# A change to a kernel

A Trainium2 kernel in raw Bass for eight cores. Each change is traced through the code before it is run; then its result is given, and at the end why.

## The inputs

From the reference program:

~~~python
D_MODEL = 1024
BATCH = 32
SEQ = 2048
DEPTH = 1
HEAD_DIM = 64
ROPE_THETA = 10000.0
BAND_BLOCK = 128
A_Q_HEADS = 8
A_KV_HEADS = 2
A_REP = A_Q_HEADS // A_KV_HEADS
A_WINDOW = 128
B_Q_HEADS = 8
B_KV_HEADS = 2
B_REP = B_Q_HEADS // B_KV_HEADS
CMP_BLOCK = 32
CMP_STRIDE = 16
CMP_HIDDEN = 256
SLC_BLOCK = 64
SLC_TOP_N = 16
B_WINDOW = 512
FFN_HIDDEN = ((-(-8 * D_MODEL // 3) + 255) // 256) * 256
ALPHA = (2 * DEPTH) ** 0.25
BETA = (8 * DEPTH) ** -0.25
LN_EPS = 1e-5
NEG = -1e30
BIG = 1e9
A_Q = A_Q_HEADS * HEAD_DIM
A_KV = A_KV_HEADS * HEAD_DIM
B_Q = B_Q_HEADS * HEAD_DIM
B_KV = B_KV_HEADS * HEAD_DIM
N_NSA_GATES = 3 * B_Q_HEADS
SPLIT_SIZES = (A_Q, A_KV, A_KV, B_Q, B_KV, B_KV, B_KV, B_KV, B_KV, B_KV, N_NSA_GATES, 2 * D_MODEL)
D_IN = A_Q + 2 * A_KV + B_Q + 6 * B_KV + N_NSA_GATES + 2 * D_MODEL
kernel_name = "hybrid_swa_sink_nsa_gated_deepnorm"
def setup_inputs(seed: int = 0) -> dict:
    key = jax.random.key(seed)
    ks = jax.random.split(key, 24)
    L = DEPTH
    def nrm(k, shape, scale):
        return jax.random.normal(k, shape, jnp.float32) * scale
    fan_c = CMP_BLOCK * HEAD_DIM
    return {
        "x": nrm(ks[0], (BATCH, SEQ, D_MODEL), 1.0),
        "w_in": nrm(ks[1], (L, D_MODEL, D_IN), D_MODEL ** -0.5),
        "sinks": nrm(ks[2], (L, A_Q_HEADS), 0.5),
        "cmp_pe_k": nrm(ks[3], (L, CMP_BLOCK, HEAD_DIM), 0.1),
        "cmp_w1_k": nrm(ks[4], (L, fan_c, CMP_HIDDEN), fan_c ** -0.5),
        "cmp_b1_k": nrm(ks[5], (L, CMP_HIDDEN), 0.01),
        "cmp_w2_k": nrm(ks[6], (L, CMP_HIDDEN, HEAD_DIM), CMP_HIDDEN ** -0.5),
        "cmp_pe_v": nrm(ks[7], (L, CMP_BLOCK, HEAD_DIM), 0.1),
        "cmp_w1_v": nrm(ks[8], (L, fan_c, CMP_HIDDEN), fan_c ** -0.5),
        "cmp_b1_v": nrm(ks[9], (L, CMP_HIDDEN), 0.01),
        "cmp_w2_v": nrm(ks[10], (L, CMP_HIDDEN, HEAD_DIM), CMP_HIDDEN ** -0.5),
        "w_proj_a": nrm(ks[11], (L, A_Q, D_MODEL), A_Q ** -0.5),
        "w_proj_b": nrm(ks[12], (L, B_Q, D_MODEL), B_Q ** -0.5),
        "w_out": nrm(ks[13], (L, D_MODEL, D_MODEL), BETA * D_MODEL ** -0.5),
        "ln1_g": 1.0 + nrm(ks[14], (L, D_MODEL), 0.01),
        "ln1_b": nrm(ks[15], (L, D_MODEL), 0.01),
        "w_gate": nrm(ks[16], (L, D_MODEL, FFN_HIDDEN), D_MODEL ** -0.5),
        "w_up": nrm(ks[17], (L, D_MODEL, FFN_HIDDEN), D_MODEL ** -0.5),
        "w_down": nrm(ks[18], (L, FFN_HIDDEN, D_MODEL), BETA * FFN_HIDDEN ** -0.5),
        "ln2_g": 1.0 + nrm(ks[19], (L, D_MODEL), 0.01),
        "ln2_b": nrm(ks[20], (L, D_MODEL), 0.01),
    }
~~~

## The kernel

This version passes the check below. Parts that the changes do not touch are left out, as marked.

~~~python
import numpy as np
from contextlib import ExitStack
import concourse.bass as bass
import concourse.mybir as mybir
from concourse.bass_utils import run_bass_kernel_spmd
F32 = mybir.dt.float32
BF16 = mybir.dt.bfloat16
AF = mybir.ActivationFunctionType
ALU = mybir.AluOpType
D = 1024
S = 2048
NT = 16
# ... lines 13 to 52 left out
    for qt in range(16):
# ... lines 54 to 63 left out
    tt = (np.arange(8, NT)[None, :, None] * 128 + np.arange(128)[:, None, None])
# ... lines 65 to 117 left out
    for kv in ("k", "v"):
# ... lines 119 to 130 left out
W_KC, W_VC, W_K1, W_KW, W_QA, W_QB, W_GM, W_P, W_G, W_U = 0, 1, 2, 4, 5, 9, 13, 29, 37, 59
# ... lines 132 to 164 left out
M_PT = 163520
# ... lines 166 to 169 left out
M_OT = 178176
# ... lines 171 to 175 left out
        self.handle = handle
# ... lines 177 to 179 left out
    def mark(self, *key, by=1):
        self.n += by
        self.marks[key] = self.n
        return by
    def at(self, *key):
        if self.known is None:
            return 0
        return self.known[key]
class Engine:
# ... lines 189 to 191 left out
    def wait_ge(self, sem, value):
        if value > self.passed.get(id(sem), 0):
            self.q.wait_ge(sem.handle, value)
            self.passed[id(sem)] = value
def bf(ap):
    return ap.bitcast(BF16)
def block_units(c, g):
    q0 = 4 * c
    units = [("c", g, q0, 0)]
    for qt in range(q0, q0 + 4):
        units += [("a", g, qt, kt) for kt in (qt - 1, qt) if kt >= 0]
    for qt in range(q0, q0 + 4):
# ... lines 204 to 206 left out
        own = [kt for kt in range(lo, qt) if kt != qt - 4]
        units += [("w", g, qt, kt) for kt in own]
        if qt >= 4:
            units.append(("w", g, qt, qt - 4))
        units.append(("w", g, qt, qt))
        units += [("s", g, qt, kt) for kt in range(qt + 1)]
    return units
class Plan:
    RINGS = {"z": 2, "t": 3, "o": 4, "row": 3, "hb": 2}
    def __init__(self):
        self.pe = []
        self.table = {"act": [], "dve": [], "pool": [], "sp": []}
        self.bank = {}
        self.before = {}
# ... lines 221 to 226 stand in the diff
        self.t_user = []
        self.row_user = []
        self.rset, self.set_of, self.o_of, self.z_of = [], {}, {}, {}
        self.done = {}
# ... lines 231 to 236 left out
        self.solo = True
        self.ptr = 0
# ... lines 239 to 241 left out
        self.y_ready = 0.0
# ... lines 243 to 249 left out
    def push(self, eng, t, *step):
        self.table[eng].append((t, 0, step))
        if eng == "act":
            self.act_t += 0.65
    def take(self, ring, ready):
        i = self.count[ring]
        self.count[ring] += 1
        return i, max(ready, self.rel.get((ring, i - self.RINGS[ring]), 0.0))
    def claim(self, item, b):
        self.bank[item] = b
        if self.user[b] is None:
            self.first[b] = item
            self.before.setdefault(item, [])
# ... lines 263 to 280 stand in the diff
        self.w_first.append(block not in self.w_seen)
        self.w_seen.setdefault(block, j)
        self.w_last.append(items[-1])
        for it in items:
            self.w_of.setdefault(it, []).append(j)
    def kv(self, kv, tc):
        it = ("kv", kv, tc)
        e = self.dense(it, 1.75)
# ... lines 289 to 292 left out
    def half(self, n, h, st):
        tj, st = self.take("t", st)
        self.t_user.append(("ro", n, h))
        self.push("dve", st, "rope", n, h, tj)
        d = st + (1.45 if self.rset[n][0] != "kw" else 1.6)
# ... lines 298 to 306 left out
    def rope_set(self, kind, k, tc):
        n = len(self.rset)
# ... lines 309 to 316 stand in the diff
            for h in range(2):
                zi, sz = self.take("z", ends[h] + 0.2)
                self.z_of[n, h] = zi
                self.push("act", sz, "zq", n, h, zi)
                self.push("sp", sz + 0.85, "qd", n, h, zi)
                self.rel["z", zi] = sz + 3.6
                st = max(st, sz + 0.75)
        d = self.half(n, 0, st)
        self.free(a, d)
        if kind != "kw":
# ... lines 327 to 338 stand in the diff
        self.push("dve", e + 0.1, "cb", kv, hc)
        st = max(e + 0.4, self.rel.get(("gel", hc), 0.0))
        self.push("act", st, "gx", kv, hc)
        self.free(it, st + 0.5)
        self.push("dve", st + 0.5, "gel", kv, hc)
        self.push("act", st + 1.7, "gs", kv, hc)
        self.push("dve", st + 2.3, "h1", kv, hc)
        self.rel["gel", hc] = st + 2.8
    def comp_out(self):
        e = self.dense(("kcmp",), 0.4, self.rel["gel", 1])
        self.push("act", e + 0.2, "kcmp")
        self.free(("kcmp",), e + 4.2)
        for g in range(2):
            e = self.dense(("cva", g), 0.3)
            self.push("dve", e + 0.2, "cva", g)
            self.free(("cva", g), e + 0.6)
    def merge(self, c, fc):
        for x in sorted(self.later):
            if x[1][0] == "otr" and x[1][3] // 4 <= c:
                self.later.remove(x)
                self.transpose(*x)
        self.use(W_GM + fc, [("g", c, fc, 0)])
        self.use(W_P + fc, [("p", c, fc, 0), ("p", c, fc, 1)])
        self.use(W_GM + 8 + fc, [("g", c, fc, 1)])
        tj, ready = self.take("t", 0.0)
# ... lines 364 to 377 stand in the diff
    def row(self, what, tt, t):
        ri, rs = self.take("row", max(0.0, t - 12.0))
        self.row_user.append((what, tt))
# ... lines 381 to 389 left out
    def c2(self, tt):
# ... lines 391 to 400 stand in the diff
        self.push("sp", t, "hst", tt, ri)
# ... lines 402 to 407 stand in the diff
        self.rel["hb", self.h_slot[tt]] = e
# ... lines 409 to 414 stand in the diff
        for tc in range(2):
            g, u = ("gu", p, hc, tc, 0), ("gu", p, hc, tc, 1)
            e = self.dense(g, 1.75, self.hT_at if hc == 0 else 0.0)
# ... lines 418 to 420 left out
            e = self.dense(u, 1.75)
# ... lines 422 to 426 left out
    def down(self, tt):
        ri, ready = self.row("hrow", tt, self.t)
        for ch in range(2):
            it = ("dn", tt, ch)
            e = self.dense(it, 4.8, self.act_ready - 4.0)
# ... lines 432 to 434 left out
        t = self.norm(2, tt, ri, sd + 0.9)
# ... lines 436 to 453 stand in the diff
        for u in self.pairs[i]:
            kind, g, qt, kt = u
            if kind == "s" and qt >= 8 or kind == "w" and (kt == qt or kt == qt - 4) and qt >= 8:
                if ("aug", g, qt) not in self.done:
                    self.emit_until(("aug", g, qt))
                after = max(after, self.aug_ready[g, qt])
            dur += 0.3 if kt == qt or kind == "a" else 0.23
        it = ("S", i)
        a = 2 * (i % 2)
# ... lines 463 to 469 stand in the diff
            if kind == "c":
# ... lines 471 to 474 left out
            elif kt == qt and kind in "as":
                self.stage_free["b" if kind == "s" else "a", qt % 2] = t0 + dur + 0.1
                if kind == "a" and qt % 4 < 2:
                    self.push("dve", t0 + dur + 0.2, "stA", g, qt + 2)
        self.t = t0 + dur
        self.done[it] = self.t
        st = max(self.t + 0.15, self.act_t)
        self.table["act"].append((st, 0, ("exp", i)))
        self.act_t = st + 1.05
        self.exp_end[i] = st + 1.05
        self.drained[a] = self.drained[a + 1] = st + 1.05
    def value_product(self, i):
# ... lines 487 to 489 left out
        for u in self.pairs[i]:
            kind, g, qt, kt = u
# ... lines 492 to 494 left out
            if kt == k0:
                self.run += 1
# ... lines 497 to 503 stand in the diff
            kind, g, qt, kt = u
            if kind != "c" and kt != qt:
# ... lines 506 to 508 left out
            if kind == "a":
                self.push("dve", t, "da", g, qt)
                self.drained[b] = t + 1.2
                self.later.append((t + 1.4, ("otr", "a", g, qt)))
            elif kind == "c":
                self.push("dve", t, "dc", g, qt)
                self.drained[b] = t + (1.5 if qt < 8 else 2.6)
                if qt >= 8:
                    self.later.append((t + 5.0, ("aug", g, qt)))
            else:
                self.push("dve", t, "db", g, qt, kind)
                self.drained[b] = t + 1.2
# ... lines 521 to 529 left out
        while item not in self.done:
# ... lines 531 to 541 left out
    def make(self):
# ... lines 543 to 545 left out
        self.solo, self.ptr = False, 0
        n0 = 0
        for c in range(4):
            for g in range(2):
# ... lines 550 to 565 stand in the diff
        n = len(self.pairs)
        self.value_product(n - 2)
        self.value_product(n - 1)
        while self.later:
            x = min(self.later)
# ... lines 571 to 627 stand in the diff
        T = self.T = self.t
        for b in range(8):
            self.before[self.first[b]].append((-1, self.user[b]))
        n = len(self.w_block)
        for j in range(n):
            t = self.done[self.w_last[j - 6]] - (T if j < 6 else 0.0)
            self.table["sp"].append((t + 0.1, 0, ("w", j)))
            self.table["pool"].append((t + 0.1, 0, ("w", j)))
            if self.w_first[j]:
                self.table["sp"].append((t + 6.0, 0, ("ws", j)))
        for c in range(4):
            t = self.done["gu", c // 2, NHC - 1, 1, 1] - T + 0.2 + 0.1 * c
            self.table["pool"].append((t, 0, ("xT", c)))
        ends = {}
        for n, (kind, k, tc) in enumerate(self.rset):
# ... lines 643 to 648 left out
        for n, (kind, k, tc) in enumerate(self.rset):
# ... lines 650 to 663 left out
        t = self.done["c2", 15, 1]
# ... lines 665 to 667 left out
        for eng, rows in self.table.items():
            out = []
            for i, (t, d, step) in enumerate(rows):
# ... lines 671 to 674 left out
                out.append((t, i, d, step))
            self.table[eng] = [(d, step) for t, i, d, step in sorted(out, key=lambda r: r[:2])]
    @staticmethod
# ... lines 678 to 684 stand in the diff
        "a_const", "a_z", "a_kc", "a_v", "a_gx", "a_gs", "a_kcmp", "a_exp", "a_tg", "a_hbf", "a_hT", "a_silu",
# ... lines 686 to 707 left out
        self.plan = Plan()
# ... lines 709 to 712 left out
    def at(self, name, off, shape, dt):
        return self.nc.alloc_sbuf_tensor_at(name, list(shape), dt, offset=self.base + off)
# ... lines 715 to 746 left out
    def place(self):
        at = self.at
# ... lines 749 to 759 left out
        self.tt = [at("t%d" % i, M_T + 4096 * i, [128, 2, 512], F32) for i in range(3)]
# ... lines 761 to 763 left out
        self.Ksl = at("Ksl", M_KS, [128, 2, S], BF16)
        self.Kwa = at("Kwa", M_KW, [128, 2, S], BF16)
        self.V = at("V", M_V, [128, 6, NT, 65], BF16)
        self.gates = at("gates", M_G, [128, NT, 24], F32)
# ... lines 768 to 774 stand in the diff
        self.acc = [at("acc%d" % i, M_ACC + 1024 * i, [128, 256], F32) for i in range(2)]
# ... lines 776 to 782 stand in the diff
        self.w1 = [at("w1k", M_WOUT, [128, 16, 256], BF16), at("w1v", M_WOUT + 8192, [128, 16, 256], BF16)]
# ... lines 784 to 786 left out
        for sq in range(-1, self.nseq + 1):
# ... lines 788 to 790 left out
    def back(self, sq, i, n, ring):
        q, r = divmod(sq * n + i - ring, n)
        return (q, r) if q >= 0 else None
    def slot(self, sq, i, n, ring):
        return (sq * n + i) % ring
# ... lines 796 to 809 left out
    def pe_bank_free(self, pe, sq, item):
        s = self.sems
        for d, it in self.plan.before[item]:
            q = sq + d
            if q < 0:
                continue
            k = it[0]
            if k == "kv":
                pe.wait_ge(s["a_kc"], s["a_kc"].at(q, it[1], it[2]))
            elif k == "r":
                pe.wait_ge(s["v_t"], s["v_t"].at(q, it[1], 0 if self.plan.rset[it[1]][0] == "kw" else 1))
            elif k == "v":
                pe.wait_ge(s["a_v"], s["a_v"].at(q, it[1]))
            elif k == "c1":
                pe.wait_ge(s["a_gx"], s["a_gx"].at(q, it[1], it[2]))
            elif k == "kcmp":
                pe.wait_ge(s["a_kcmp"], s["a_kcmp"].at(q))
            elif k == "cva":
                pe.wait_ge(s["v_cva"], s["v_cva"].at(q, it[1]))
            elif k == "g":
                pe.wait_ge(s["a_tg"], s["a_tg"].at(q, it[1], it[2], it[3]))
            elif k == "p":
                pe.wait_ge(s["v_tm"], s["v_tm"].at(q, it[1], it[2], it[3]))
            elif k == "c2":
                pe.wait_ge(s["v_pre"], s["v_pre"].at(q, 1, it[1], it[2]))
            elif k == "dn":
                pe.wait_ge(s["v_pre"], s["v_pre"].at(q, 2, it[1], it[2]))
            elif k == "htr":
                pe.wait_ge(s["a_hT"], s["a_hT"].at(q, it[1]))
            elif k in ("otr", "aug"):
                pe.wait_ge(s["v_tr"], s["v_tr"].at(q, it))
            elif k == "S":
                pe.wait_ge(s["a_exp"], s["a_exp"].at(q, it[1]))
            elif k == "gu" and it[4] == 0:
                pe.wait_ge(s["a_silu"], s["a_silu"].at(q, it[1], it[2], it[3]))
            elif k == "gu":
                pe.wait_ge(s["v_act"], s["v_act"].at(q, it[1], it[2], it[3]))
            elif it[1] == "a":
                pe.wait_ge(s["v_otok"], s["v_otok"].at(q, it[2], it[3]))
            elif it[1] == "c":
                pe.wait_ge(s["v_acc"], s["v_acc"].at(q, it[2], it[3]))
            else:
                pe.wait_ge(s["v_tmp"], s["v_tmp"].at(q, it[1], it[2], it[3]))
# ... lines 853 to 883 left out
    def wait_block_free(self, eng, sq, j):
# ... lines 885 to 888 left out
        eng.wait_ge(s["p_dense"], s["p_dense"].at(b[0], self.plan.w_last[b[1]]))
# ... lines 890 to 892 left out
    def pool_input(self, pool, sq, c):
# ... lines 894 to 897 left out
        if sq > 0:
            pool.wait_ge(s["p_dense"], s["p_dense"].at(sq - 1, ("gu", c // 2, NHC - 1, 1, 1)))
# ... lines 900 to 905 left out
    def pool_step(self, pool, sq, step):
# ... lines 907 to 917 left out
        elif k == "wv":
            if sq == 0:
                g.dma_start(out=self.wv[:], in_=dr["wv"]).then_inc(s["d_cast_wv"].handle, s["d_cast_wv"].mark(sq, by=16))
        elif k == "eblk":
            if sq > 0:
                pool.wait_ge(s["p_dense"], s["p_dense"].at(sq - 1, self.last_down(sq - 1)))
            for i in range(2):
                g.dma_start(out=self.Ksl[64:96, i, :], in_=dr["eblk"]).then_inc(s["d_eblk"].handle, s["d_eblk"].mark(sq, by=16))
        elif k == "wout":
            if sq == 0:
                pool.wait_ge(s["p_dense"], s["p_dense"].at(sq, ("c1", 1, 1)))
# ... lines 929 to 941 left out
        elif k == "y":
# ... lines 943 to 945 left out
            if c > 0:
                pool.wait_ge(s["p_dense"], s["p_dense"].at(sq, ("c2", 4 * c - 1, 1)))
# ... lines 948 to 965 left out
    def wait_down_region(self, eng, sq):
        s = self.sems
        eng.wait_ge(s["p_dense"], s["p_dense"].at(sq, ("c2", NT - 1, 1)))
# ... lines 969 to 994 left out
    def pool_branch(self, pool, sq, gr, qt, kind):
# ... lines 996 to 1005 left out
        if b is not None:
            pool.wait_ge(s["p_dense"], s["p_dense"].at(b[0], ("otr", "b", b[1], b[2])))
# ... lines 1008 to 1027 left out
    def sp_step(self, sp, sq, step):
# ... lines 1029 to 1050 left out
        elif k == "w1":
            kv = step[1]
            if sq > 0:
                sp.wait_ge(s["p_dense"], s["p_dense"].at(sq - 1, self.last_down(sq - 1)))
# ... lines 1055 to 1057 left out
        elif k == "wv":
            if sq > 0:
                sp.wait_ge(s["p_dense"], s["p_dense"].at(sq - 1, self.last_down(sq - 1)))
                sp.wait_ge(s["d_store"], s["d_store"].at("wv"))
                q.dma_start(out=self.wv[:], in_=dr["wv_b"]).then_inc(s["d_wv"].handle, s["d_wv"].mark(sq, by=16))
        elif k == "wsv":
            if sq == 0:
# ... lines 1065 to 1069 left out
                q.dma_start(out=dr["wv_b"], in_=self.wv[:]).then_inc(s["d_store"].handle, s["d_store"].mark("wv", by=16))
                s["d_store"].marks[("w1",)] = s["d_store"].n
        elif k == "wout":
            if sq > 0:
                sp.wait_ge(s["p_dense"], s["p_dense"].at(sq, ("c1", 1, 1)))
# ... lines 1075 to 1093 left out
        elif k == "lnw":
            ln = step[1]
            if ln == 2:
                sp.wait_ge(s["v_row"], s["v_row"].at(sq, 1, NT - 1))
            elif sq > 0:
                sp.wait_ge(s["v_row"], s["v_row"].at(sq - 1, 2, NT - 1))
# ... lines 1100 to 1106 left out
        elif k in ("xrow", "hrow"):
# ... lines 1108 to 1132 left out
    def sp_rope_table(self, sp, sq, u):
# ... lines 1134 to 1136 left out
        elif sq > 0:
            sp.wait_ge(s["v_t"], s["v_t"].at(sq - 1, *self.plan.rope_last[6 - u]))
# ... lines 1139 to 1145 stand in the diff
        q, c = (sq, tc - 1) if tc > 0 else (sq - 1, 3)
        if q >= 0:
            last = max(i for u, i in self.plan.pair_of.items() if u[0] in kind and u[1] == gr and u[2] // 4 == c)
            sp.wait_ge(s["p_score"], s["p_score"].at(q, last))
    def sp_plain_queries(self, sp, sq, n, h, zi):
        s, q = self.sems, self.nc.sync
        kind, k, tc = self.plan.rset[n]
# ... lines 1153 to 1159 left out
    def sp_rotated(self, sp, sq, n, h, oi):
        s, q = self.sems, self.nc.sync
        kind, k, tc = self.plan.rset[n]
# ... lines 1163 to 1170 left out
        elif kind == "kw":
            for hf in range(2):
                for g in range(2):
                    q.dma_start(out=self.Kwa[32 * hf:32 * hf + 32, g, ts_], in_=o[64 * hf + 32 * g:64 * hf + 32 * g + 32, :]
# ... lines 1175 to 1184 left out
                    d.handle, d.mark(sq, oi, by=16))
        s["d_o%d" % (oi % 4)].marks[(sq, "set", n, h)] = d.n
# ... lines 1187 to 1204 stand in the diff
            i = self.slot(sq, j, self.n_w, 6)
            d = s["d_wc%d" % i] if sq == 0 and self.plan.w_first[j] else s["d_wr%d" % i]
            pe.wait_ge(d, d.at(sq, j))
            w.append(self.wr[i])
        if k in ("kv", "r", "g", "gu"):
            tc = it[2] if k == "kv" else it[1] if k == "g" else 2 * it[1] + it[3] if k == "gu" else self.plan.rset[it[1]][2]
            if k == "gu":
# ... lines 1212 to 1225 stand in the diff
        elif k == "kcmp":
            pe.wait_ge(s["v_h1"], s["v_h1"].at(sq, 1, 1))
# ... lines 1228 to 1241 left out
        elif k == "c2":
            tt, hf = it[1:]
# ... lines 1244 to 1250 stand in the diff
            tt = it[1]
            tb = bf(bank)
# ... lines 1253 to 1266 left out
        else:
# ... lines 1268 to 1271 left out
            else:
                pe.wait_ge(s["g_ot"], s["g_ot"].at(sq, g, qt))
# ... lines 1274 to 1280 stand in the diff
    def pe_compress(self, pe, sq, kv, hc, bank):
        s, t = self.sems, self.nc.tensor
# ... lines 1283 to 1290 left out
        for m in range(16):
            i = t.matmul(bank[:, 0:254], self.w1[kv][:, m, hc * 128:(hc + 1) * 128],
                         self.kc2[kv][:, :, m % 8, m // 8:m // 8 + 127], start=m == 0, stop=m == 15)
        return i
    def pe_wait_keys(self, eng, sq, kind, kt):
# ... lines 1296 to 1300 left out
    def pe_scores(self, pe, sq, i_):
        s, t = self.sems, self.nc.tensor
        self.pe_bank_free(pe, sq, ("S", i_))
        for j, (kind, g, qt, kt) in enumerate(self.plan.pairs[i_]):
            sb = self.bank[2 * (i_ % 2) + j]
            sh = sb.rearrange("p (h c) -> p h c", c=128)
            q0 = qt % 4 * 128
            k = {"a": g, "c": 2 + g, "s": 2 + g, "w": 2 + g}[kind]
            n = self.plan.set_of["q", k, qt // 4]
            if kind == "c":
                for h in range(2):
                    d = s["d_z%d" % (self.plan.z_of[n, h] % 2)]
                    pe.wait_ge(d, d.at(sq, "q", n, h))
                pe.wait_ge(s["a_kcmp"], s["a_kcmp"].at(sq))
                i = t.matmul(sb, self.kcmpV[:, g, qt, :], self.Qn[g][:, :, q0:q0 + 128], start=True, stop=True)
                continue
            for h in range(2):
                d = s["d_o%d" % (self.plan.o_of[n, h] % 4)]
                pe.wait_ge(d, d.at(sq, "set", n, h))
            if kind == "a":
                pe.wait_ge(s["v_stage"], s["v_stage"].at(sq, "A", g, qt))
                for h in range(2):
                    a, b = q0 + 64 * h, 64 * h
                    i = t.matmul(sh[:, :, b:b + 64], self.stA[qt % 2][:, 2 * (kt == qt) + h, :], self.QA[g][:, :, a:a + 64],
                                 start=True, stop=True)
            elif kt == qt or kind == "w" and kt == qt - 4:
                pe.wait_ge(s["v_stage"], s["v_stage"].at(sq, "B", g, qt))
                if qt >= 8:
                    pe.wait_ge(s["v_tr"], s["v_tr"].at(sq, ("aug", g, qt)))
                p0 = 0 if kind == "s" else 4 if kt == qt else 8
                for h in range(4):
                    a, b = q0 + 32 * h, 32 * h
                    i = t.matmul(sh[:, :, b:b + 32], self.stB[qt % 2][:, p0 + h, :], self.QB[g][:, :, a:a + 32],
                                 start=True, stop=True)
            else:
                self.pe_wait_keys(pe, sq, kind, kt)
                ks = slice(kt * 128, (kt + 1) * 128)
                if kind == "w":
                    i = t.matmul(sb, self.Kwa[0:64, g, ks], self.QB[g][0:64, :, q0:q0 + 128], start=True, stop=True)
                elif qt < 8:
                    i = t.matmul(sb, self.Ksl[0:64, g, ks], self.QB[g][0:64, :, q0:q0 + 128], start=True, stop=True)
                else:
                    pe.wait_ge(s["v_tr"], s["v_tr"].at(sq, ("aug", g, qt)))
                    pe.wait_ge(s["d_eblk"], s["d_eblk"].at(sq))
                    i = t.matmul(sb, self.Ksl[0:96, g, ks], self.QB[g][0:96, :, q0:q0 + 128], start=True, stop=True)
        i.then_inc(s["p_score"].handle, s["p_score"].mark(sq, i_))
    def pe_values(self, pe, sq, i_):
# ... lines 1348 to 1354 stand in the diff
        n = len(self.plan.pairs[i_])
# ... lines 1356 to 1361 stand in the diff
            pv = self.bank[self.plan.bank[run]]
            w = 97 if kind == "c" and qt >= 8 else 65
            for h in range(4):
                v = self.cva[g][:, 0:w] if kind == "c" else self.V[:, {"a": 0, "s": 2, "w": 4}[kind] + g, kt, :]
                i = t.matmul(pv[:, h * w:(h + 1) * w], pt[:, j * 512 + h * 128:j * 512 + (h + 1) * 128], v,
                             start=kt == first and h == 0, stop=last and h == 3, skip_group_check=True)
            if last:
                i.then_inc(s["p_pv"].handle, s["p_pv"].mark(sq, "run", kind, g, qt))
            elif j == n - 1:
                i.then_inc(s["p_pv"].handle, s["p_pv"].mark(sq, "pair"))
        s["p_pv"].marks[(sq, i_)] = s["p_pv"].n
# ... lines 1373 to 1378 left out
    def act_step(self, act, sq, step):
# ... lines 1380 to 1392 left out
        elif k == "zq":
# ... lines 1394 to 1397 left out
            act.wait_ge(s["p_dense"], s["p_dense"].at(sq, it))
# ... lines 1399 to 1402 left out
        elif k == "v":
            tt = step[1]
            bk = self.bank[self.plan.bank["v", tt]]
            act.wait_ge(s["p_dense"], s["p_dense"].at(sq, ("v", tt)))
# ... lines 1407 to 1409 left out
        elif k == "gx":
            kv, hc = step[1:]
            act.wait_ge(s["p_dense"], s["p_dense"].at(sq, ("c1", kv, hc)))
# ... lines 1413 to 1424 left out
        elif k == "kcmp":
            bk = self.bank[self.plan.bank["kcmp",]]
            act.wait_ge(s["p_dense"], s["p_dense"].at(sq, ("kcmp",)))
# ... lines 1428 to 1432 left out
        elif k == "tg":
            c, fc, i, tj = step[1:]
            act.wait_ge(s["p_dense"], s["p_dense"].at(sq, ("g", c, fc, i)))
# ... lines 1436 to 1438 left out
        elif k == "hbf":
# ... lines 1440 to 1442 left out
            if b is not None:
                act.wait_ge(s["p_dense"], s["p_dense"].at(b[0], ("htr", b[1])))
            a.copy(out=self.hbf[tt % 2][:], in_=self.rows[self.slot(sq, ri, 32, 3)][:]).then_inc(
                s["a_hbf"].handle, s["a_hbf"].mark(sq, tt))
        elif k == "hT":
            tt = step[1]
            act.wait_ge(s["p_dense"], s["p_dense"].at(sq, ("htr", tt)))
            a.copy(out=self.xT[:, :, tt * 128:(tt + 1) * 128],
                   in_=bf(self.bank[self.plan.bank["htr", tt]]).rearrange("p (a b) -> p a b", b=128)).then_inc(
                s["a_hT"].handle, s["a_hT"].mark(sq, tt))
        else:
            p, hc, tc, tj = step[1:]
            act.wait_ge(s["p_dense"], s["p_dense"].at(sq, ("gu", p, hc, tc, 0)))
# ... lines 1456 to 1458 left out
    def act_compression_input(self, act, sq, kv, tc):
        s, a = self.sems, self.nc.scalar
        act.wait_ge(s["p_dense"], s["p_dense"].at(sq, ("kv", kv, tc)))
# ... lines 1462 to 1480 left out
    def dve_run(self, dve, sq, step):
        s, v = self.sems, self.nc.vector
        k = step[0]
        if k == "start":
            if sq > 0:
                dve.wait_ge(s["p_dense"], s["p_dense"].at(sq - 1, self.last_down(sq - 1)))
# ... lines 1487 to 1491 left out
        elif k == "cb":
            if sq == 0:
                kv, hc = step[1:]
                j = 2 * kv + hc
                dve.wait_ge(s["p_dense"], s["p_dense"].at(sq, ("c1", kv, hc)))
# ... lines 1497 to 1513 left out
        elif k == "cva":
            g = step[1]
            dve.wait_ge(s["p_dense"], s["p_dense"].at(sq, ("cva", g)))
            v.tensor_scalar(out=self.cva[g][0:127, 0:64], in0=self.bank[self.plan.bank["cva", g]][0:127, 0:64], scalar1=0.5,
                            scalar2=None, op0=ALU.mult).then_inc(s["v_cva"].handle, s["v_cva"].mark(sq, g))
        elif k in ("stA", "stB"):
# ... lines 1520 to 1528 left out
        elif k == "tm":
# ... lines 1530 to 1532 left out
            dve.wait_ge(s["p_dense"], s["p_dense"].at(sq, ("p", c, fc, i)))
            v.scalar_tensor_tensor(out=t, in0=t, scalar=1.0, in1=self.bank[self.plan.bank["p", c, fc, i]], op0=ALU.add,
                                   op1=ALU.mult).then_inc(s["v_tm"].handle, s["v_tm"].mark(sq, c, fc, i))
        elif k in ("pre", "pre2"):
            tt, hf, ri = step[1:]
# ... lines 1538 to 1541 left out
            dve.wait_ge(s["p_dense"], s["p_dense"].at(sq, (what, tt, hf)))
            v.scalar_tensor_tensor(out=x, in0=x, scalar=al, in1=self.bank[self.plan.bank[what, tt, hf]], op0=ALU.mult,
                                   op1=ALU.add).then_inc(s["v_pre"].handle, s["v_pre"].mark(sq, ln, tt, hf))
        elif k == "ln":
# ... lines 1546 to 1548 left out
            for hf in range(2):
                v.bn_stats(out=st[:, 6 * hf:6 * hf + 6], in_=x[:, hf * 512:(hf + 1) * 512]).then_inc(
# ... lines 1551 to 1565 left out
        else:
            p, hc, tc, tj = step[1:]
            if (p, hc, tc) == (0, 0, 0):
                dve.wait_ge(s["g_ot"], s["g_ot"].at(sq, 1, NT - 1))
            dve.wait_ge(s["a_silu"], s["a_silu"].at(sq, p, hc, tc))
            dve.wait_ge(s["p_dense"], s["p_dense"].at(sq, ("gu", p, hc, tc, 1)))
# ... lines 1572 to 1574 left out
    def dve_rope(self, dve, sq, n, h, tj):
        s, v = self.sems, self.nc.vector
        kind, k, tc = self.plan.rset[n]
# ... lines 1578 to 1583 left out
        dve.wait_ge(s["p_dense"], s["p_dense"].at(sq, ("r", n, 0 if kind == "kw" else 1)))
# ... lines 1585 to 1596 left out
    def dve_stage(self, dve, sq, k, g, qt):
# ... lines 1598 to 1600 left out
        if k == "stA":
# ... lines 1602 to 1604 left out
            for j, kt in ((0, qt - 1), (2, qt)):
                if kt < 0:
                    continue
                self.pe_wait_keys(dve, sq, "a", kt)
# ... lines 1609 to 1615 left out
        for kind, j, kt, src in (("s", 0, qt, self.Ksl), ("w", 4, qt, self.Kwa), ("w", 8, qt - 4, self.Kwa)):
            if kt < 0:
                continue
            self.pe_wait_keys(dve, sq, kind, kt)
# ... lines 1620 to 1622 left out
    def dve_mixer_a(self, dve, sq, g, qt):
# ... lines 1624 to 1633 left out
        if b is not None:
            dve.wait_ge(s["p_dense"], s["p_dense"].at(b[0], ("otr", "a", b[1], b[2])))
# ... lines 1636 to 1638 left out
    def dve_compressed(self, dve, sq, g, qt):
        s, v = self.sems, self.nc.vector
        sm = self.small
# ... lines 1642 to 1647 stand in the diff
        v.reciprocal(out=sm[:, 12:16], in_=sm[:, 8:12]).then_inc(s["v_step"].handle, s["v_step"].mark())
# ... lines 1649 to 1670 left out
        v.match_replace(out=work, in_to_replace=sm[:, 40:48], in_values=imp, imm_value=-3e9).then_inc(
# ... lines 1672 to 1676 left out
        if b[2] >= 8:
            dve.wait_ge(s["p_dense"], s["p_dense"].at(b[0], ("aug", b[1], b[2])))
        elif sq > 0:
            dve.wait_ge(s["p_dense"], s["p_dense"].at(sq - 1, ("aug", 1, NT - 1)))
# ... lines 1681 to 1701 left out
    def dve_lay_out(self, dve, sq, it):
        s, v = self.sems, self.nc.vector
        tb = bf(self.bank[self.plan.bank[it]])
        dve.wait_ge(s["p_dense"], s["p_dense"].at(sq, it))
# ... lines 1706 to 1739 left out
~~~

## The check

Each version is built for the chip and then run in the instruction-level simulator with its race detector on. The run must end, and the outputs must be finite and agree with the reference within bounds. A version can fail by a data race, a semaphore race, a deadlock, NaN or inf, wrong values, a read of memory that it has not written, or a refusal by the build. The simulator fills memory that was never written with NaN and refuses most reads of bytes that still belong to an earlier tile.

## Change 1, to the kernel above

~~~diff
--- before.py
+++ after.py
@@ -221,6 +221,7 @@
         self.user = [None] * 8
         self.first = [None] * 8
         self.drained = [0.0] * 8
+        self.clear = [0.0] * 8
         self.t = 0.0
         self.count = {r: 0 for r in self.RINGS}
         self.rel = {}
@@ -263,18 +264,34 @@
         else:
             self.before.setdefault(item, []).append((0, self.user[b]))
         self.user[b] = item
+    def pick(self):
+        if not self.solo:
+            return 6 if self.drained[6] <= self.drained[7] else 7
+        self.ptr += 1
+        return (self.ptr - 1) % 8
     def dense(self, item, dur, after=0.0):
-        ring = range(8) if self.solo else (6, 7)
-        b = ring[self.ptr % len(ring)]
-        self.ptr += 1
+        b = self.pick()
         self.claim(item, b)
         start = max(self.t, self.drained[b], after)
-        self.pe.append(item)
+        self.pe.append((item, 0, 1))
         self.t = start + dur
+        self.done[item] = self.t
+        return self.t
+    def halves(self, item, dur, after=0.0):
+        b = self.pick()
+        self.claim(item, b)
+        self.drained[b] = 1e9
+        self.t = max(self.t, self.clear[b], after)
+        for i in range(2):
+            self.pe.append((item, i, 2))
+            self.t += dur / 2
+            if i == 0:
+                yield
         self.done[item] = self.t
         return self.t
     def free(self, item, t):
         self.drained[self.bank[item]] = t
+        self.clear[self.bank[item]] = t
     def use(self, block, items):
         j = len(self.w_block)
         self.w_block.append(block)
@@ -309,8 +326,9 @@
         self.rset.append((kind, k, tc))
         self.set_of[kind, k, tc] = n
         a, b = ("r", n, 0), ("r", n, 1)
-        ends = [self.dense(a, 1.75)]
+        ends = [(yield from self.halves(a, 1.75))]
         if kind != "kw":
+            yield
             ends.append(self.dense(b, 1.75))
         st = ends[-1] + 0.2
         if kind == "q" and k >= 2:
@@ -327,12 +345,14 @@
             d = self.half(n, 1, d)
             self.free(a, d)
             self.free(b, d)
+        yield
         return n
     def value(self, tt):
         it = ("v", tt)
-        e = self.dense(it, 1.45)
+        e = yield from self.halves(it, 1.45)
         self.push("act", e + 0.2, "v", tt)
         self.free(it, e + 1.2)
+        yield
     def comp(self, kv, hc):
         it = ("c1", kv, hc)
         e = self.dense(it, 1.9, self.kc_ready)
@@ -364,14 +384,16 @@
         self.t_user.append(("y", c, fc))
         for i in range(2):
             g, p = ("g", c, fc, i), ("p", c, fc, i)
-            e = self.dense(g, 1.75)
+            e = yield from self.halves(g, 1.75)
             st = max(e + 0.2, ready)
             self.push("act", st, "tg", c, fc, i, tj)
             self.free(g, st + 0.7)
+            yield
             e2 = self.dense(p, 0.9, self.ot_ready.get(c, 0.0))
             sd = max(e2 + 0.2, st + 0.8)
             self.push("dve", sd, "tm", c, fc, i, tj)
             self.free(p, sd + 0.8)
+            yield
         self.push("pool", sd + 0.9, "y", c, fc, tj)
         self.rel["t", tj] = sd + 2.4
         self.y_ready = sd + 2.4
@@ -391,10 +413,12 @@
         ri, ready = self.row("xrow", tt, self.t)
         for hf in range(2):
             it = ("c2", tt, hf)
-            e = self.dense(it, 1.75, max(self.y_ready, 0.0))
+            e = yield from self.halves(it, 1.75, max(self.y_ready, 0.0))
             sd = max(e + 0.2, ready)
             self.push("dve", sd, "pre", tt, hf, ri)
             self.free(it, sd + 0.8)
+            if hf == 0:
+                yield
         t = self.norm(1, tt, ri, sd + 0.9)
         hi, st = self.take("hb", t)
         self.push("act", st, "hbf", tt, ri, hi)
@@ -402,6 +426,7 @@
         self.rel["row", ri] = max(t + 3.0, st + 1.2)
         self.h_at[tt] = st + 1.2
         self.h_slot[tt] = hi
+        yield
     def htr(self, tt):
         it = ("htr", tt)
         e = self.dense(it, 0.7, self.h_at[tt])
@@ -409,6 +434,7 @@
         self.push("act", e + 0.2, "hT", tt)
         self.free(it, e + 1.3)
         self.hT_at = e + 1.4
+        yield
     def channel(self, p, hc):
         tj, ready = self.take("t", 0.0)
         self.t_user.append(("act", p, hc))
@@ -436,18 +462,24 @@
         self.push("sp", t, "out", tt, ri)
         self.rel["row", ri] = t + 3.0
     def attend(self, i0, i1, fill):
+        total = sum(n for n, f in fill)
+        pieces = (None for n, f in fill for x in f())
         k = 0
         for i in range(i0, i1):
             self.score(i)
             self.value_product(i - 2)
             self.late()
-            while k < len(fill) and k * (i1 - i0) < len(fill) * (i - i0 + 1):
-                fill[k]()
+            while k < total and k * (i1 - i0) < total * (i - i0 + 1):
+                next(pieces, None)
                 k += 1
                 self.late()
-        while k < len(fill):
-            fill[k]()
-            k += 1
+        for x in pieces:
+            pass
+    @staticmethod
+    def run_all(fill):
+        for n, f in fill:
+            for x in f():
+                pass
     def score(self, i):
         after = 0.0
         dur = 0.0
@@ -463,7 +495,7 @@
         for b in (a, a + 1):
             self.claim(it, b)
             after = max(after, self.drained[b])
-        self.pe.append(it)
+        self.pe.append((it, 0, 1))
         t0 = max(self.t, after)
         for u in self.pairs[i]:
             kind, g, qt, kt = u
@@ -497,7 +529,7 @@
                 r = ("run", kind, g, qt)
                 self.claim(r, 4 + self.run % 2)
                 start = max(start, self.drained[4 + self.run % 2])
-        self.pe.append(("P", i))
+        self.pe.append((("P", i), 0, 1))
         self.t = start + 0.13 * len(self.pairs[i])
         self.done["P", i] = self.t
         for u in self.pairs[i]:
@@ -550,16 +582,20 @@
                 n1 = n0 + len(block_units(c, g))
                 fill = []
                 if g == 0:
+                    fill += self.queries(c, 1)
+                    if c == 0:
+                        fill += self.keys(1) + [(2, lambda tt=tt: self.value(tt)) for tt in range(4, 8)] + self.keys(2)
                     if c >= 1:
-                        fill += self.queries(c, 1)
                         if c >= 2:
-                            fill += [lambda tt=4 * c - 6: self.htr(tt), lambda tt=4 * c - 5: self.htr(tt)]
-                        fill += [lambda c=c, f=f: self.merge(c - 1, f) for f in range(6)]
+                            fill += [(1, lambda tt=4 * c - 6: self.htr(tt)), (1, lambda tt=4 * c - 5: self.htr(tt))]
+                        fill += [(6, lambda c=c, f=f: self.merge(c - 1, f)) for f in range(6)]
                 else:
+                    if c == 0:
+                        fill += self.keys(3) + [(2, lambda tt=tt: self.value(tt)) for tt in range(8, 16)]
                     if c < 3:
                         fill += self.queries(c + 1, 0)
                     if c >= 1:
-                        fill += [lambda c=c, f=f: self.merge(c - 1, f) for f in range(6, 8)]
+                        fill += [(6, lambda c=c, f=f: self.merge(c - 1, f)) for f in range(6, 8)]
                         fill += self.outs(c - 1)
                 self.attend((n0 + 1) // 2, (n1 + 1) // 2 if (c, g) != (3, 1) else len(self.pairs), fill)
                 n0 = n1
@@ -571,57 +607,53 @@
             self.later.remove(x)
             self.transpose(*x)
         self.solo, self.ptr = True, 0
-        self.htr(10)
-        self.htr(11)
-        for f in range(8):
-            self.merge(3, f)
-        for x in self.outs(3):
-            x()
+        self.run_all([(1, lambda: self.htr(10)), (1, lambda: self.htr(11))])
+        self.run_all([(6, lambda f=f: self.merge(3, f)) for f in range(8)])
+        self.run_all(self.outs(3))
         self.push("sp", self.t, "wd")
         self.channel_mixer()
         self.finish_tables()
     def queries(self, c, g):
         def go(k):
-            n = self.rope_set("q", k, c)
+            n = len(self.rset)
             for h in range(2):
                 self.use((W_QA, W_QB)[k // 2] + 2 * (k % 2) + h, [("r", n, h)])
-        return [lambda: go(2 + g), lambda: go(g)]
+            return self.rope_set("q", k, c)
+        return [(3, lambda: go(2 + g)), (3, lambda: go(g))]
+    def keys(self, tc):
+        def go(kind):
+            n = len(self.rset)
+            if kind == "kw":
+                self.use(W_KW, [("r", n, 0)])
+            else:
+                for h in range(2):
+                    self.use(W_K1 + h, [("r", n, h)])
+            return self.rope_set(kind, 0, tc)
+        return [(3, lambda: go("k1")), (2, lambda: go("kw"))]
     def outs(self, c):
         t = 4 * c
-        return [lambda: self.c2(t), lambda: self.c2(t + 1), lambda: self.c2(t + 2), lambda: self.htr(t),
-                lambda: self.c2(t + 3), lambda: self.htr(t + 1)]
+        return [(4, lambda: self.c2(t)), (4, lambda: self.c2(t + 1)), (4, lambda: self.c2(t + 2)), (1, lambda: self.htr(t)),
+                (4, lambda: self.c2(t + 3)), (1, lambda: self.htr(t + 1))]
     def prologue(self):
         for kv in range(2):
             self.use((W_KC, W_VC)[kv], [("kv", kv, tc) for tc in range(4)])
             for tc in range(4):
                 self.kv(kv, tc)
-        for h in range(2):
-            self.use(W_K1 + h, [("r", 2 * i, h) for i in range(4)])
-        self.use(W_KW, [("r", 2 * i + 1, 0) for i in range(4)])
-        for x, tc in enumerate((1, 2, 3, 0)):
-            self.rope_set("k1", 0, tc)
-            self.rope_set("kw", 0, tc)
-            if x in (1, 2):
-                self.comp(x - 1, 0)
-                self.comp(x - 1, 1)
-        for tt in range(8):
-            self.value(tt)
+        self.run_all(self.keys(0))
+        for kv in range(2):
+            for hc in range(2):
+                self.comp(kv, hc)
+        self.run_all(self.queries(0, 0))
+        self.run_all([(2, lambda tt=tt: self.value(tt)) for tt in range(4)])
         self.comp_out()
-        for tt in range(8, NT):
-            self.value(tt)
-        for g in range(2):
-            for x in self.queries(0, g):
-                x()
     def channel_mixer(self):
         for p in range(2):
             for hc in range(NHC):
                 for i in range(2):
                     self.use((W_G, W_U)[i] + hc, [("gu", p, hc, tc, i) for tc in range(2)])
                 self.channel(p, hc)
-                if p == 0 and hc == 4:
-                    self.htr(14)
-                if p == 0 and hc == 6:
-                    self.htr(15)
+                if p == 0 and hc in (4, 6):
+                    self.run_all([(1, lambda: self.htr(12 + hc // 2))])
             for tt in range(8 * p, 8 * p + 8):
                 self.down(tt)
     def finish_tables(self):
@@ -678,7 +710,7 @@
     def rope_use(kind, tc):
         if kind == "q" and tc >= 1:
             return 3 + tc
-        return (3, 0, 1, 2)[tc]
+        return tc
 class Program:
     SEMS = [
         "p_dense", "p_score", "p_pv",
@@ -768,7 +800,7 @@
         self.pt = [at("pt%d" % i, M_PT + 2048 * i, [128, 1024], BF16) for i in range(3)]
         self.otA = [at("otA%d" % i, M_OTOK + 512 * i, [128, 256], BF16) for i in range(3)]
         self.otB = [at("otB%d" % i, M_OTOK + 1536 + 512 * i, [128, 256], BF16) for i in range(2)]
-        self.wv = at("wv", M_PT, [128, 8, 408], BF16)
+        self.wv = at("wv", M_OT + 8192, [128, 8, 408], BF16)
         self.small = at("small", M_SM, [128, 64], F32)
         self.imp = at("imp", M_SM + 256, [128, 64], F32)
         self.selb = at("selb", M_SM + 512, [128, 96], BF16)
@@ -776,7 +808,7 @@
         self.tmpo = [at("tmpo%d" % i, M_ACC + 2048 + 1024 * i, [128, 256], F32) for i in range(2)]
         self.h1T = at("h1T", M_ACC, [128, 2, 2, 254], BF16)
         self.OT = [at("OT%d" % i, M_OT + 8192 * i, [128, 8, 512], BF16) for i in range(2)]
-        self.kc2 = [at("kc2", M_OT, [128, 2, 8, 128], BF16), at("vc2", M_OT + 8192, [128, 2, 8, 128], BF16)]
+        self.kc2 = [at("kc2", M_OT, [128, 2, 8, 128], BF16), at("vc2", M_OT + 4096, [128, 2, 8, 128], BF16)]
         self.yT = at("yT", M_YT, [128, 8, 512], BF16)
         self.gel = [at("gel%d" % i, M_YT + 4064 * i, [128, 4, 254], F32) for i in range(2)]
         self.Wout = at("Wout", M_WOUT, [128, 8, D], BF16)
@@ -1139,7 +1171,7 @@
             if u == 1:
                 sp.wait_ge(s["p_dense"], s["p_dense"].at(sq - 1, self.last_down(sq - 1)))
         d = s["d_rope%d" % (u % 2)]
-        tc = (1, 2, 3, 0, 1, 2, 3)[u]
+        tc = (0, 1, 2, 3, 1, 2, 3)[u]
         self.nc.sync.dma_start(out=self.rope[u % 2][:], in_=self.dr["rope"][tc]).then_inc(d.handle, d.mark(sq, u, by=16))
     def wait_queries_read(self, sp, sq, kind, gr, tc):
         s = self.sems
@@ -1187,18 +1219,19 @@
     def pe_program(self):
         pe = Engine(self.nc.tensor)
         for sq in range(self.nseq):
-            for item in self.plan.pe:
-                self.pe_item(pe, sq, item)
-    def pe_item(self, pe, sq, it):
+            for item, part, parts in self.plan.pe:
+                if item[0] == "S":
+                    self.pe_scores(pe, sq, item[1])
+                elif item[0] == "P":
+                    self.pe_values(pe, sq, item[1])
+                else:
+                    self.pe_item(pe, sq, item, part, parts)
+    def pe_item(self, pe, sq, it, part, parts):
         s, t = self.sems, self.nc.tensor
         k = it[0]
-        if k == "S":
-            self.pe_scores(pe, sq, it[1])
-            return
-        if k == "P":
-            self.pe_values(pe, sq, it[1])
-            return
-        self.pe_bank_free(pe, sq, it)
+        if part == 0:
+            self.pe_bank_free(pe, sq, it)
+        n0, n1 = 8 * part // parts, 8 * (part + 1) // parts
         bank = self.bank[self.plan.bank[it]]
         w = []
         for j in self.plan.w_of.get(it, []):
@@ -1212,14 +1245,14 @@
                 pe.wait_ge(s["a_hT"], s["a_hT"].at(sq, 4 * tc + 3))
             else:
                 pe.wait_ge(s["d_xT%d" % tc], s["d_xT%d" % tc].at(sq))
-            for c in range(8):
+            for c in range(n0, n1):
                 i = t.matmul(bank, w[0][:, c, :], self.xT[:, c, tc * 512:(tc + 1) * 512], start=c == 0, stop=c == 7)
         elif k == "v":
             tt = it[1]
             d = s["d_cast_wv" if sq == 0 else "d_wv"]
             pe.wait_ge(d, d.at(sq))
             pe.wait_ge(s["d_xT%d" % (tt // 4)], s["d_xT%d" % (tt // 4)].at(sq))
-            for c in range(8):
+            for c in range(n0, n1):
                 i = t.matmul(bank[:, 0:408], self.xT[:, c, tt * 128:(tt + 1) * 128], self.wv[:, c, :], start=c == 0, stop=c == 7)
         elif k == "c1":
             i = self.pe_compress(pe, sq, it[1], it[2], bank)
@@ -1244,7 +1277,7 @@
             pe.wait_ge(s["g_y"], s["g_y"].at(sq, tt // 4, 7))
             d = s["d_cast_wout" if sq == 0 else "d_wout"]
             pe.wait_ge(d, d.at(sq))
-            for c in range(8):
+            for c in range(n0, n1):
                 i = t.matmul(bank, self.yT[:, c, tt % 4 * 128:(tt % 4 + 1) * 128], self.Wout[:, c, hf * 512:(hf + 1) * 512],
                              start=c == 0, stop=c == 7)
         elif k == "htr":
@@ -1274,7 +1307,8 @@
                 ot = self.otB[qt % 2]
             for j in range(2):
                 i = t.transpose(bf(bank)[:, j * 128:(j + 1) * 128], ot[:, j * 128:(j + 1) * 128], self.ident[:])
-        i.then_inc(s["p_dense"].handle, s["p_dense"].mark(sq, it))
+        if part == parts - 1:
+            i.then_inc(s["p_dense"].handle, s["p_dense"].mark(sq, it))
     @staticmethod
     def a_slot(sq, g, qt):
         return (32 * sq + 8 * (qt // 4) + 4 * g + qt % 4) % 3
@@ -1348,7 +1382,6 @@
         s, t = self.sems, self.nc.tensor
         pe.wait_ge(s["a_exp"], s["a_exp"].at(sq, i_))
         if i_ == 0:
-            pe.wait_ge(s["a_v"], s["a_v"].at(sq, NT - 1))
             pe.wait_ge(s["v_start"], s["v_start"].at(sq))
             pe.wait_ge(s["v_cva"], s["v_cva"].at(sq, 1))
         pt = self.pt[self.slot(sq, i_, len(self.plan.pairs), 3)]
@@ -1356,6 +1389,8 @@
         for j, (kind, g, qt, kt) in enumerate(self.plan.pairs[i_]):
             first = {"a": max(0, qt - 1), "c": 0, "s": 0, "w": max(0, qt - 3)}[kind]
             last = kind == "c" or kt == qt
+            if kind != "c":
+                pe.wait_ge(s["a_v"], s["a_v"].at(sq, kt))
             run = ("run", kind, g, qt)
             if kt == first:
                 self.pe_bank_free(pe, sq, run)
@@ -1642,6 +1677,7 @@
         w = 97 if qt >= 8 else 65
         pvc = self.bank[self.plan.bank["run", "c", g, qt]][:, 0:4 * w].rearrange("p (h c) -> p h c", c=w)
         dve.wait_ge(s["p_pv"], s["p_pv"].at(sq, "run", "c", g, qt))
+        dve.wait_ge(s["a_v"], s["a_v"].at(sq, qt))
         v.tensor_scalar(out=sm[:, 8:12], in0=pvc[:, :, 64], scalar1=1e-30, scalar2=None, op0=ALU.max).then_inc(
             s["v_step"].handle, s["v_step"].mark())
         self.dve_step(dve)
~~~

### Trace

1. Hunks in order.
- `Plan.__init__`: adds `clear`.
- `pick`/`dense`/`halves`/`free`: PSUM bank choice; `pe` entries become `(item, part, parts)`.
- `rope_set`, `value`, `merge`, `c2`, `htr`: become generators with yields.
- `attend`/`run_all`: consume counted pieces.
- `score`, `value_product`: triples appended.
- `make`: keys 1 to 3, values 4 to 15 and the g=1 queries of chunk 0 move into attention.
- `queries`/`keys`/`outs`/`prologue`/`channel_mixer`: rewritten to match; key weight blocks load four times.
- `rope_use` and `sp_rope_table`: table order becomes 0,1,2,3,1,2,3.
- `wv` moves from `M_PT` to `M_OT + 8192`, `vc2` to `M_OT + 4096`.
- `pe_program`/`pe_item`: matmul range `n0..n1`, `p_dense` only on the last part.
- `pe_values`: the wait on `a_v` of tile 15 becomes one per `kt`; `dve_compressed` gains a wait on `a_v` of `qt`.

2. Generators and counts. `rope_set("q")` yields once in `halves`, once before b, once at the end: 3, as declared. "kw" gives 2, `value` 2, `merge` 2×3 = 6, `c2` 2+1+1 = 4, `htr` 1. `go` is not a generator: it calls `use`, then returns the `rope_set` generator, and `for x in f()` starts it at once, so `n = len(self.rset)` agrees in both. A wrong count would lose no piece, because `for x in pieces: pass` drains the rest. Every printed caller iterates the generators, so none is silently dropped. `12 + hc // 2` gives 14 and 15 for hc 4 and 6, as before.

3. Can another item take a bank between two halves? `halves` sets `drained[b] = 1e9`. If b is 6, `6 if self.drained[6] <= self.drained[7] else 7` returns 7 for every transpose that `late()` or `emit_until` inserts; if b is 7 it returns 6. In `rope_set`, a stays at 1e9 until `self.free(a, d)`, past the yield, and b takes the other bank. Pieces come from one sequential generator, so two items are never half done. In solo mode pieces run back to back and the ring of 8 does not return in time. Scores use banks 0 to 3 and runs use 4 and 5. Closed.

4. Accumulation. First half: `range(0, 4)`, `start` at c=0. Second half: `range(4, 8)`, `stop` at c=7. For "kv" and "p", parts=1 gives `range(0, 8)`. The Trainium skill's PSUM page says `first_mm` clears only its own bank on its quadrants, so work in other banks between the halves leaves the partial sum alone. `pe_bank_free` at part 0 suffices, since the bank has no consumer until the last part marks `p_dense`. Weight and xT waits repeat harmlessly at part 1; the block's `w_last` mark comes with the final part.

5. Weight ring. New uses: j0,j1 KC,VC; j2,j3,j4 keys(0); j5 to j8 queries(0,0); j9 to j12 queries(0,1); j13 to j15 keys(1); j16 to j18 keys(2); j19 to j21 keys(3). Items consume blocks in that order, so j waiting on `w_last[j-6]` points backwards. Does the reload of K1 at j13 precede its own store on SP? The store of j2 stands at `done[w_last[-4]] - T + 6.0`, a negative time, because eight `down` tiles of two 4.8 µs halves follow the last `gu` blocks. The reload stands at `done[w_last[7]] + 0.1`, in the prologue or later. Store first. For QA/QB, j9's store follows `done[w_last[3]]` by 6.0 and its reuse comes in chunk 1. PE picks `d_wc` or `d_wr` by `w_first[j]`, and slots use the new `n_w`.

6. Rope tables. Keys tc 0 to 3 use u 0 to 3, chunk 0 queries use u=0, and chunk 1 queries use u=4, tc=1 in `(0,1,2,3,1,2,3)[4]`. First uses run u = 0, 1, 2, 3, 4, with both g=0 and g=1 queries of chunk 0 before keys(1). The two-buffer ring therefore meets uses in order. Cross-sequence users are still `6 - u` for u 0 and 1, with matching parity.

7. Queries ahead of scores. A block of odd length lets the last pair of (0,0) hold `("c", 1, 0, 0)`, which waits for queries(0,1). Those are 6 pieces of 6+5+8+5 = 24, first in the fill, so they are emitted about a quarter through the block, before that last pair. Keys(1) and values 4 to 7 finish before chunk 1; keys(2), keys(3) and values 8 to 15 finish by the end of chunk 0. PE thus never waits for an item later in its own list.

8. Merge before its transposes? The last two value products of chunk 0 land in the first two iterations of (1,0). With about 29 pairs and 42 pieces, three pieces have been taken by the end of the second iteration, and merge starts at the seventh. Its loop over `self.later` then catches every chunk 0 "otr". Later chunks have more pairs per piece.

9. Who writes V before each read? `pe.wait_ge(s["a_v"], s["a_v"].at(sq, kt))` precedes each non-"c" product. Chunk 0 reads kt 0 to 3, whose values are in the prologue. Gates at qt: "dc" gets its own `a_v` wait; "db" follows `p_pv` of a run whose last tile is kt == qt, for which PE already waited. A next-sequence V write waits `p_dense` of its `v`, behind all previous PE reads.

10. The moved bytes. `wv` is 8·408·2 = 6528 B, inside OT[1]'s 8192. `kc2` and `vc2` are 2·8·128·2 = 4096 B each, filling OT[0] exactly. The compressions read them in the prologue, before any transpose. The last reader of `wv` on PE is v15 in (0,1). A chunk 1 transpose follows on PE, and the copy into OT[1] waits for that transpose's `p_dense`. The choice of OT by chunk parity is in omitted lines. Reload in later sequences waits `last_down(sq - 1)`, after merge 3 read OT.

11. The other reader is the DMA `out=dr["wv_b"], in_=self.wv[:]` in sequence 0. Is an OT[1] write ordered after it? No printed wait near `dve_lay_out` names `d_store`. In the old layout the first `exp` wrote the same bytes through `pt`, and no hunk removes a `d_store` wait. An ordering before exp(0) would carry through `a_exp`, P and the transposes to OT[1]. The wait itself is in omitted lines, as is the place of "wsv" in SP's table. Residual risk: a race, or a blocked exp if that store was timed after v15.

12. Engine order. ACT, DVE and SP tables are sorted by modelled times. `halves` starts from `clear[b]`, which `free` sets together with `drained`; in attention only banks 6 and 7 are picked, and their printed releases go through `free`. The transpose body is omitted. `v` is pushed at e+0.2, after its second half, and its bank is freed at e+1.2, so the order stays causal. The old `a_v` wait on tile 15 would have deadlocked PE, and it is removed in the same change.

13. Weighing. No printed line gives a certain failure. The riskiest new access is the copy into OT[1] over `wv`: PE order closes its matmul readers, while the store DMA depends on an omitted wait that no hunk touches. Next is a deadlock through the sorted tables, for which no cycle was found. The forecast is a pass.

Verdict before the run: it passes the check (chance of passing: 71 in 100).

### Result

The version passed the check. It also gave the right result on a Trainium2 chip.

## Why change 1 passed

A near version deadlocked:

~~~text
DeadlockException: Deadlock detected!
simulate(): machine quiescent with 5 timeline(s) still parked — deadlock:
  Core 0: PE waits for DVE, DVE waits for PE.
  Core 0: PE is stuck at I-7140 (EventSemaphore, just before kernel.py:1309): v_t (Sem121) is 9 and must be >= 11. DVE I-45032 (TensorTensor, kernel.py:1630) would add 1, but comes 7 instructions after I-45025, where DVE is stuck; 166 more instructions would add to it.
  Core 0: DVE is stuck at I-45025 (EventSemaphore, just before kernel.py:1749): p_dense (Sem100) is 30 and must be >= 31. PE I-7143 (Matmult, kernel.py:1309) would add 1, but comes 3 instructions after I-7140, where PE is stuck; 2125 more instructions would add to it.
[cut]
~~~

From that version to this one:

~~~diff
--- before.py
+++ after.py
@@ -330,5 +330,5 @@
         if kind != "kw":
             yield
-            ends.append((yield from self.halves(b, 1.75)))
+            ends.append(self.dense(b, 1.75))
         st = ends[-1] + 0.2
         if kind == "q" and k >= 2:
@@ -620,5 +620,5 @@
                 self.use((W_QA, W_QB)[k // 2] + 2 * (k % 2) + h, [("r", n, h)])
             return self.rope_set("q", k, c)
-        return [(4, lambda: go(2 + g)), (4, lambda: go(g))]
+        return [(3, lambda: go(2 + g)), (3, lambda: go(g))]
     def keys(self, tc):
         def go(kind):
@@ -630,5 +630,5 @@
                     self.use(W_K1 + h, [("r", n, h)])
             return self.rope_set(kind, 0, tc)
-        return [(4, lambda: go("k1")), (2, lambda: go("kw"))]
+        return [(3, lambda: go("k1")), (2, lambda: go("kw"))]
     def outs(self, c):
         t = 4 * c
~~~

The tight spot is a `rope_set` suspended between its halves while `attend` calls `self.late()`, which can insert a transpose. Item a's bank is marked by `self.drained[b] = 1e9` and stays held until `self.free(a, d)`, past a `yield`. `pick` then sends a transpose to the other bank. This works only while at most one of banks 6 and 7 is held. Here b comes from `ends.append(self.dense(b, 1.75))`, and no yield lies between that call and the frees of a and b.

The near version used `yield from self.halves(b, 1.75)`, which suspends with both banks at 1e9. Then `6 if self.drained[6] <= self.drained[7] else 7` returns 6, one of the held banks.

The message fits. PE stops just before the `t.transpose` line, waiting for `v_t`, the wait that `pe_bank_free` makes when the bank's last user is an "r" item. The rotation that would add to `v_t` comes 7 instructions after DVE's own stop. By its line number that stop is likely in `dve_lay_out`, waiting for this transpose's `p_dense`, which PE I-7143 would add 3 instructions after I-7140. PE waits for the rotation, and the rotation stands behind the transpose's consumer.

The rule comes from the code: a bank may be claimed only if its last user's release needs nothing later on PE. The changed piece counts 4 to 3 only follow the removed yield.

The trace in hindsight. Step 3 decided it: it asked whether a transpose can take a bank between two halves, and cited the 1e9 mark and `self.free(a, d)`. It did not say that `dense(b)` must be free of yields, which is the line the near version lacked.

Step 7's "A block of odd length lets the last pair of (0,0) hold" applies: that block has 4+7+10+10 = 31 units, so its last unit shares a pair with `("c", 1, 0, 0)`; the order it concludes stands.

Step 4 is wrong to name "p" beside "kv": the loops changed to `range(n0, n1)` serve "kv", "r", "g", "gu", "v" and "c2", and no hunk touches the loop of "p". Since "p" is issued whole and its loop is unchanged, the conclusion on accumulation stands.

Step 11 rested on left-out waits for the `wv` store, and step 12 on the left-out transpose body; the passing run settles both doubts for the simulator, and the chip run gave the right result.

To carry over. When an item that holds one of two PSUM banks is split so that other work may be emitted between its parts, check every suspension point for a state where both banks are held, because the picker then still returns one of them.
